# A change to a kernel

A Trainium2 kernel in Tile. Each change is traced through the code before it is run; then its result is given, and at the end why.

## The inputs

From the reference program:

~~~python
D_MODEL = 2048
BATCH = 1
SEQ = 256
DEPTH = 1
DA_HEADS = 8
DA_HEAD_DIM = 64
DA_V_DIM = 2 * DA_HEAD_DIM
NSA_HEADS = 16
NSA_KV_GROUPS = 4
NSA_HEADS_PER_GROUP = NSA_HEADS // NSA_KV_GROUPS
NSA_HEAD_DIM = 64
CMP_BLOCK = 32
CMP_STRIDE = 16
CMP_HIDDEN = 256
SLC_BLOCK = 64
SLC_TOPK = 16
N_LOCAL_BLOCKS = 2
WINDOW = 512
Q_BLOCK = 128
REL_BUCKETS = 32
REL_MAX_DIST = 128
REL_HEADS = DA_HEADS + NSA_HEADS
PEER_HEADS = 8
PEER_NKEYS = 128
PEER_EXPERTS = PEER_NKEYS * PEER_NKEYS
PEER_KEY_DIM = 128
PEER_TOPK = 16
PEER_CHUNK = 128
DN_ALPHA = (2 * DEPTH) ** 0.25
DN_BETA = (8 * DEPTH) ** -0.25
LN_EPS = 1e-5
NEG = -1e30
FORCE_SCORE = 1e4
DA_QK_W = DA_HEADS * 2 * DA_HEAD_DIM
DA_V_W = DA_HEADS * DA_V_DIM
NSA_Q_W = NSA_HEADS * NSA_HEAD_DIM
NSA_KV_W = NSA_KV_GROUPS * NSA_HEAD_DIM
NSA_GATE_W = 3 * NSA_HEADS
IN_SIZES = (DA_QK_W, DA_QK_W, DA_V_W, NSA_Q_W, NSA_KV_W, NSA_KV_W, NSA_KV_W, NSA_KV_W, NSA_KV_W, NSA_KV_W, NSA_GATE_W, D_MODEL, D_MODEL)
~~~

The reference program's inputs, by name, type and shape:

~~~text
x: float32 [1, 256, 2048]
w_in: float32 [1, 2048, 9776]
da_lam_q: float32 [1, 2, 64]
da_lam_k: float32 [1, 2, 64]
da_subln_g: float32 [1, 128]
cmp_pe_k: float32 [1, 32, 64]
cmp_w1_k: float32 [1, 2048, 256]
cmp_w2_k: float32 [1, 256, 64]
cmp_pe_v: float32 [1, 32, 64]
cmp_w1_v: float32 [1, 2048, 256]
cmp_w2_v: float32 [1, 256, 64]
w_branch_da: float32 [1, 1024, 2048]
w_branch_nsa: float32 [1, 1024, 2048]
w_out: float32 [1, 2048, 2048]
ln1_g: float32 [1, 2048]
ln1_b: float32 [1, 2048]
peer_wq: float32 [1, 2048, 1024]
peer_subkey1: float32 [1, 128, 64]
peer_subkey2: float32 [1, 128, 64]
peer_u: float32 [1, 16384, 2048]
peer_v: float32 [1, 16384, 2048]
ln2_g: float32 [1, 2048]
ln2_b: float32 [1, 2048]
rel_bias: float32 [32, 24]
~~~

## The kernel

This version passes the check below. Parts that the changes do not touch are left out, as marked.

~~~python
import math
from contextlib import ExitStack
import numpy as np
import concourse.bass as bass
import concourse.tile as tile
from concourse import mybir
from concourse._compat import with_exitstack
F32 = mybir.dt.float32
F32R = mybir.dt.float32r
U32 = mybir.dt.uint32
I32 = mybir.dt.int32
AF = mybir.ActivationFunctionType
OP = mybir.AluOpType
AX = mybir.AxisListType
PSUM = bass.MemoryType.PSUM
DRAM = bass.MemoryType.DRAM
S = 256
D = 2048
KT = 16
HALF = 1024
ALPHA = 2.0 ** 0.25
EPS = 1e-5
BIG = 3.0e38
NEG = -1e30
NCB = 15
NCAND = 50
I2 = 128
CHUNKS = (
# ... lines 29 to 34 left out
CAND_SEGS = ((0, 1, 16), (1, 1, 8), (2, 1, 5), (3, 1, 4), (4, 1, 3), (5, 3, 2), (8, 8, 1))
def dap(t, offset, ap):
    return bass.AP(tensor=t.tensor, offset=t.offset + offset, ap=ap)
class Stream:
    def __init__(self, nc, pool, nraw, nsplit):
        self.nc = nc
        self.pool = pool
        self.nraw = nraw
        self.nsplit = nsplit
        self.jobs = []
        self.raw = {}
        self.parts = {}
        self.loaded = 0
        self.split_to = 0
        self.pos = 0
    def add(self, src, width, kind="split", dest=None):
        self.jobs.append((src, width, kind, dest))
    def load_to(self, n):
        while self.loaded < min(n, len(self.jobs)):
            src, width, _, _ = self.jobs[self.loaded]
            t = self.pool.tile([128, HALF], F32, name="raw", bufs=self.nraw)
            self.nc.sync.dma_start(t[:, :width], src)
            self.raw[self.loaded] = t
            self.loaded += 1
    def split_upto(self, n):
        while self.split_to < min(n, len(self.jobs)):
            i = self.split_to
            self.load_to(i + 1)
            _, width, kind, dest = self.jobs[i]
            if kind == "split":
                raw = self.raw.pop(i)
                hi = self.pool.tile([128, HALF], F32R, name="hi", bufs=self.nsplit)
                lo = self.pool.tile([128, HALF], F32R, name="lo", bufs=self.nsplit)
                hv, lv = hi[:, :width], lo[:, :width]
                self.nc.scalar.copy(hv, raw[:, :width])
                self.nc.vector.tensor_tensor(lv, raw[:, :width], hv.bitcast(F32), op=OP.subtract)
                self.parts[i] = (hi, lo)
            elif kind == "dest":
                raw = self.raw.pop(i)
                hv, lv = dest()
                self.nc.scalar.copy(hv, raw[:, :width])
                self.nc.vector.tensor_tensor(lv, raw[:, :width], hv.bitcast(F32), op=OP.subtract)
                self.parts[i] = None
            else:
                self.parts[i] = (self.raw.pop(i),)
            self.split_to += 1
    def take(self):
        i = self.pos
        self.pos += 1
        self.split_upto(i + 1)
        return self.parts.pop(i)
    def ahead(self):
        self.load_to(self.pos + self.nraw)
        self.split_upto(self.pos + self.nsplit - 1)
        self.load_to(self.pos + self.nraw + self.nsplit - 2)
@with_exitstack
def block_kernel(ctx, tc, x, xT, w_in, rel_bias, onehot, lamq, lamk, subln_g, pe, w1, w2k, w2v, cmask,
                 wbda, wbnsa, wout, ln1_gT, ln1_bT, ln1_g, ln1_b, wq, subk, u, v, ln2_g, ln2_b, out):
    nc = tc.nc
    V, A, PE, GP = nc.vector, nc.scalar, nc.tensor, nc.gpsimd
    ctx.enter_context(tc.manual_schedule())
    const = ctx.enter_context(tc.tile_pool(name="const", bufs=1))
    stream = ctx.enter_context(tc.tile_pool(name="stream", bufs=3))
    dram = ctx.enter_context(tc.tile_pool(name="dram", bufs=1, space=DRAM))
    psctx = ExitStack()
    ps = psctx.enter_context(tc.tile_pool(name="ps", bufs=1, space=PSUM))
    W = Stream(nc, stream, 3, 3)
    deferred = []
    slots = []
    state = {"c": 0.0}
    def flush():
        for f in deferred:
            f()
        deferred.clear()
    def step(fn):
        part = W.take()
        flush()
        state["c"] = min(state["c"] + 1.0, 2.0)
        post = None
        while slots and state["c"] > 0 and post is None:
            cost, pre, post = slots.pop(0)
            state["c"] -= cost
            if pre:
                pre()
        W.ahead()
        fn(*(part or ()))
        if post:
            post()
    def drain():
        flush()
        while slots:
            _, pre, post = slots.pop(0)
            if pre:
                pre()
            if post:
                post()
            flush()
    def bg(cost, pre, post=None):
        slots.append((cost, pre, post))
    def bank(name, bufs):
        return ps.tile([128, 512], F32, name=name, bufs=bufs)
    def mm(o, a, b, start, stop):
        PE.matmul(o, a, b, start=start, stop=stop, skip_group_check=True)
    ident = const.tile([128, 128], F32, name="ident")
# ... lines 139 to 141 left out
    iota = const.tile([128, 128], F32, name="iota")
    GP.iota(iota, pattern=[[1, 128]], base=0, channel_multiplier=0, allow_small_or_imprecise_dtypes=True)
    eps = const.tile([128, 1], F32, name="eps")
    V.memset(eps, EPS)
    bias_d = dram.tile([24, 383], F32, name="bias_d")
    skew_d = dram.tile([24, 128, 383], F32, name="skew_d")
    h_d = dram.tile([128, 2, D], F32, name="h_d")
    act_d = dram.tile([I2 // 2, 128, 512], F32, name="act_d")
    pL = ExitStack()
    lp = pL.enter_context(tc.tile_pool(name="lp", bufs=1))
    pX = ExitStack()
    xp = pX.enter_context(tc.tile_pool(name="xp", bufs=1))
    pA = ExitStack()
    xhi = xp.tile([128, KT, S], F32R, name="xhi")
    xlo = xp.tile([128, KT, S], F32R, name="xlo")
    def x_job(j):
        W.add(dap(xT, j * 1024, [[KT * S, 128], [1, 1024]]), 1024, "dest",
              lambda: [t[:, 4 * j:4 * j + 4, :].rearrange("p a b -> p (a b)") for t in (xhi, xlo)])
    plan = []
    off = 0
    for name, form, width in CHUNKS:
# ... lines 163 to 169 left out
        if name == "qn0":
            for kv in range(2):
                for j in range(4):
                    W.add(dap(w1, (kv * 4 + j) * 128 * 1024, [[1024, 128], [1, 1024]]), 1024, "raw")
                    plan.append(("w1", None, kv, j, 0))
    for n in range(4):
        for br, wt in ((0, wbda), (1, wbnsa)):
            for j in range(4):
                W.add(dap(wt, (n * 4 + j) * 128 * 1024, [[1024, 128], [1, 1024]]), 1024)
    hold = {}
    for n in range(4):
        for j in range(8):
            W.add(dap(wout, (n * 8 + j) * 128 * 1024, [[1024, 128], [1, 1024]]), 1024,
                  *(("dest", lambda j=j: hold[j]) if n == 3 else ()))
    for n in range(2):
        for j in range(8):
            W.add(dap(wq, (n * 8 + j) * 128 * 1024, [[1024, 128], [1, 1024]]), 1024)
    for i2 in range(I2):
        for j in range(2):
            W.add(dap(u, i2 * 128 * 2048 + j * 1024, [[2048, 128], [1, 1024]]), 1024)
    W.load_to(3)
    ap_ = pA.enter_context(tc.tile_pool(name="attn", bufs=1))
    early = lp.tile([128, 8192], F32, name="gates")
    relb = ap_.tile([64, 24], F32, name="relb")
# ... lines 194 to 198 left out
    def bias_mm():
        bps = bank("lg", 2)
        PE.matmul(bps[0:24, 0:383], relb, oneh, start=True, stop=True)
        deferred.append(lambda: V.tensor_copy(brow, bps[0:24, 0:383]))
    def bias_skew(k):
        if k == 0:
            nc.sync.dma_start(bias_d, brow)
        else:
            nc.sync.dma_start(skew_d[6 * k - 6:6 * k],
                              dap(bias_d, 383 * 6 * (k - 1), [[383, 6], [0, 128], [1, 383]]))
    for _ in range(12):
# ... lines 210 to 213 left out
        bg(4, lambda k=k: bias_skew(k))
    def bcast(dst, src, n):
        GP.dma_start(dst, dap(src, 0, [[0, 128], [1, n]]))
    lq = early[:, 768:896]
    lk = early[:, 896:1024]
    gsub = ap_.tile([128, 128], F32, name="gsub")
# ... lines 220 to 222 left out
    cm = ap_.tile([128, 2, 2, NCB], F32, name="cm")
    GP.dma_start(cm, cmask)
    pet = ap_.tile([128, 2, 16], F32, name="pet")
    GP.dma_start(pet, pe)
    w2ks = ap_.tile([128, 2, 128], F32, name="w2ks")
    w2vs = ap_.tile([128, 2, 64], F32, name="w2vs")
# ... lines 229 to 231 left out
    nlam = ap_.tile([128, 1], F32, name="nlam")
    lsum = ap_.tile([128, 2], F32, name="lsum")
    lam_init = 0.8 - 0.6 * math.exp(0.0)
    def lam():
        V.tensor_tensor(lq, lq, lk, op=OP.mult)
        V.tensor_reduce(out=lsum, in_=lq.rearrange("p (a b) -> p a b", a=2), op=OP.add, axis=AX.X)
        A.activation(lsum, lsum, AF.Exp)
        V.tensor_tensor(nlam, lsum[:, 1:2], lsum[:, 0:1], op=OP.subtract)
        V.tensor_scalar(nlam, nlam, -lam_init, None, op0=OP.add)
    bg(1, lam)
    qdT = ap_.tile([128, 8, S], F32, name="qdT")
    kdT = ap_.tile([128, 8, S], F32, name="kdT")
    qnT = ap_.tile([128, 8, S], F32, name="qnT")
    vd = ap_.tile([128, 2, 1024], F32, name="vd")
    ksT = ap_.tile([128, 2, 2, S], F32, name="ksT")
    kwT = ap_.tile([128, 2, 2, S], F32, name="kwT")
    vm = ap_.tile([128, 2, 560], F32, name="vm")
    cT = early[:, 1024:2048].rearrange("p (a s) -> p a s", a=4)
    AT = [early[:, 2048 + 1024 * i:2048 + 1024 * i + 960].rearrange("p (a g c) -> p a g c", a=16, g=4)
          for i in range(2)]
    gt = {}
    hidK = ap_.tile([128, 2, 4, NCB], F32, name="hidK")
    hidV = ap_.tile([128, 2, 4, 4, 32], F32, name="hidV")
    kcT = ap_.tile([128, 4, NCB], F32, name="kcT")
    vcb = ap_.tile([128, 4, 256], F32, name="vcb")
    on = lp.tile([128, 2, D], F32, name="r1")
    o_sb = on[:, :, 0:1024]
    n_sb = on[:, :, 1024:2048]
    gsig = ap_.tile([128, 2, 48], F32, name="gsig")
    GP.memset(hidV, 0.0)
    GP.memset(vcb, 0.0)
    def evac_T(name, acc):
        for b in range(2):
# ... lines 265 to 269 left out
            elif name in ("kd0", "kd1"):
                k = 4 * int(name[2]) + 2 * b
                A.copy(kdT[:, k:k + 2, :], src)
            elif name[0] == "g":
                if not gt:
                    gt["g"] = lp.tile([128, 32, S], F32, name="gates")
                k = 4 * int(name[1]) + 2 * b
                A.copy(gt["g"][:, k:k + 2, :], src)
            elif name == "kk":
                dst = ksT if b == 0 else kwT
                A.copy(dst[:, :, 0, :], src)
                V.tensor_copy(dst[0:64, :, 1, :], src[64:128])
                V.tensor_copy(dst[64:128, :, 1, :], src[0:64])
            else:
                A.copy(cT[:, 2 * b:2 * b + 2, :], src)
        if name == "cc":
            build_AT()
    def evac_N(name, width, acc):
        for t in range(2):
            dst = vd if name[1] == "d" else vm
            k = int(name[2]) * width
            A.copy(dst[:, t, k:k + width], acc[t][:, :width])
        if name == "vm1":
            A.activation(gsig, vm[:, :, 512:560], AF.Exp, scale=-1.0)
            V.tensor_scalar(gsig, gsig, 1.0, None, op0=OP.add)
            V.reciprocal(gsig, gsig)
    def build_AT():
        for kv in range(2):
            for g in range(4):
                src = cT[64 * (g % 2):64 * (g % 2) + 64, 2 * kv + g // 2, :]
                for jj in range(2):
                    s = bass.AP(tensor=src.tensor, offset=src.offset + jj,
                                ap=[list(src.ap[0]), [2, 16], [16, NCB]])
                    V.tensor_tensor(AT[kv][64 * jj:64 * jj + 64, :, g, :], s,
                                    pet[64 * jj:64 * jj + 64, kv, :, None].to_broadcast([64, 16, NCB]), op=OP.add)
    tbs = {}
    def load_tb(h):
        if h < 24 and h not in tbs:
            t = ap_.tile([128, S], F32, name="tb", bufs=4)
            GP.dma_start(t, dap(skew_d, h * 128 * 383 + 127, [[382, 128], [1, S]]))
            tbs[h] = t
    units = [("da", h) for h in range(8)] + [(br, h) for h in range(16) for br in ("slc", "win")]
    ust = {}
    def u_logits(un):
        kind, h = un
        st = ust[un] = {}
        if kind == "da":
            load_tb(h)
# ... lines 318 to 337 left out
    def u_softmax(un):
        kind, h = un
        st = ust[un]
# ... lines 341 to 343 left out
        nm = ap_.tile([128, 4], F32, name="nm", bufs=3)
        sm = ap_.tile([128, 4], F32, name="sm", bufs=6)
        st["P"] = []
        for m, lg in enumerate(st["lg"]):
            P = ap_.tile([128, 384], F32, name="P", bufs=4)
# ... lines 349 to 355 left out
        rs = ap_.tile([128, 4], F32, name="rs", bufs=6)
        V.reciprocal(rs[:, 0:2 * n], sm[:, 0:2 * n])
        if kind == "da":
            c = ap_.tile([128, 2], F32, name="cda", bufs=3)
# ... lines 360 to 373 left out
    def u_trans(un):
        st = ust[un]
        tp = bank("tp", 1)
        P = st["P"][0]
        for b in range(3):
            PE.transpose(tp[:, 128 * b:128 * b + 128], P[:, 128 * b:128 * b + 128], ident)
        st["tp"] = tp
    def u_evac(un):
        st = ust[un]
        wt = ap_.tile([128, 384], F32, name="wt", bufs=3)
        if un[1] % 2 == 0:
            A.copy(wt, st["tp"][:, 0:384])
        else:
            V.tensor_copy(wt, st["tp"][:, 0:384])
        st["wt"] = wt
    def u_pv(un):
        kind, h = un
        st = ust[un]
        if kind == "da":
            n, vv, c0 = 128, vd, h * 128
        else:
            n, vv, c0 = 64, vm, (0 if kind == "slc" else 256) + (h // 4) * 64
        pv = bank("pv", 1)
        wt = st["wt"]
        mm(pv[:, n:2 * n], wt[:, 0:128], vv[:, 0, c0:c0 + n], True, False)
        mm(pv[:, n:2 * n], wt[:, 128:256], vv[:, 1, c0:c0 + n], False, True)
        mm(pv[:, 0:n], wt[:, 256:384], vv[:, 0, c0:c0 + n], True, True)
        st["pv"] = pv
    def u_out(un):
        kind, h = un
        st = ust.pop(un)
        rs, pv = st["rs"], st["pv"]
        for t in range(2):
            r = rs[:, 1 - t:2 - t]
            if kind == "da":
                V.tensor_scalar(o_sb[:, t, h * 128:h * 128 + 128], pv[:, t * 128:t * 128 + 128], r, None, op0=OP.mult)
            else:
                d = n_sb[:, t, h * 64:h * 64 + 64]
                V.scalar_tensor_tensor(d, pv[:, t * 64:t * 64 + 64], r, d, op0=OP.mult, op1=OP.add)
    def pipeline(us, pace):
        n = len(us)
        for k in range(n + 5):
            def pre(k=k):
                if 0 <= k - 1 < n:
                    u_softmax(us[k - 1])
                if 0 <= k - 3 < n:
                    u_evac(us[k - 3])
                if 0 <= k - 5 < n:
                    u_out(us[k - 5])
            def post(k=k):
                if 0 <= k < n:
                    u_logits(us[k])
                if 0 <= k - 2 < n:
                    u_trans(us[k - 2])
                if 0 <= k - 4 < n:
                    u_pv(us[k - 4])
            bg(pace, pre, post)
    def da_finish():
        sq = ap_.tile([128, 2, 1024], F32, name="vd")
        ss = ap_.tile([128, 2, 8], F32, name="ss")
        V.tensor_tensor(sq, o_sb, o_sb, op=OP.mult)
        V.tensor_reduce(out=ss, in_=sq.rearrange("p t (h e) -> p t h e", h=8), op=OP.add, axis=AX.X)
        A.activation(ss, ss, AF.Sqrt, scale=1.0 / 128.0, bias=eps)
        V.reciprocal(ss, ss)
        V.tensor_scalar(ss, ss, 1.0 - lam_init, None, op0=OP.mult)
        for t in range(2):
            ov = o_sb[:, t, :].rearrange("p (h e) -> p h e", h=8)
            V.tensor_tensor(ov, ov, ss[:, t, :, None].to_broadcast([128, 8, 128]), op=OP.mult)
            V.tensor_tensor(ov, ov, gsub[:, None, :].to_broadcast([128, 8, 128]), op=OP.mult)
    def to_T(src, hi, lo):
        def part(b):
            tp = bank("tp", 1)
            for a in range(2):
                for t in range(2):
                    PE.transpose(tp[:, 256 * a + 128 * t:256 * a + 128 * t + 128],
                                 src[:, t, (2 * b + a) * 128:(2 * b + a) * 128 + 128], ident)
            def ev():
                tv = tp.rearrange("p (a s) -> p a s", a=2)
                A.copy(hi[:, 2 * b:2 * b + 2, :], tv)
                V.tensor_tensor(lo[:, 2 * b:2 * b + 2, :], tv, hi[:, 2 * b:2 * b + 2, :].bitcast(F32),
                                op=OP.subtract)
            deferred.append(ev)
        return part
    hps = {}
    def w1_step(kv, j, raw):
        if j == 0:
            hps[kv] = bank("acc", 4)
        wv = raw.rearrange("p (a n) -> p a n", a=4)
        for a in range(4):
            jt = 4 * j + a
            for b in range(2):
                mm(hps[kv][:, 64 * b:64 * b + 60], wv[:, a, 128 * b:128 * b + 128],
                   AT[kv][:, jt, :, :], jt == 0 and b == 0, jt == 15)
        if j == 3:
            deferred.append(lambda: w1_evac(kv))
    def w1_evac(kv):
        src = hps[kv][:, 0:128].rearrange("p (b n) -> p b n", b=2)[:, :, 0:60]
        if kv == 0:
            A.activation(hidK, src.rearrange("p b (g c) -> p b g c", g=4), AF.Gelu_apprx_tanh)
        else:
            hv = ap_.tile([128, 2, 60], F32, name="hv")
            A.activation(hv, src, AF.Gelu_apprx_tanh)
            for b in range(2):
                V.tensor_copy(hidV[:, b, :, :, 0:NCB],
                              hv[:, b, :].rearrange("p (g c) -> p g c", g=4)[:, :, None, :]
                              .to_broadcast([128, 4, 4, NCB]))
# ... lines 480 to 486 left out
        def ev():
            V.tensor_copy(kcT, p[:, 0:60].rearrange("p (g c) -> p g c", g=4))
            for r in range(4):
                V.tensor_copy(vcb[32 * r:32 * r + 32, :, 64 * r:64 * r + 64],
                              p[32 * r:32 * r + 32, 64:320].rearrange("p (g d) -> p g d", g=4))
        deferred.append(ev)
    cst = {}
    def cmp_logits():
        lgs = []
        for o in range(2):
            lg = bank("lg", 2)
            for t in range(2):
                for hp in range(8):
                    h = 2 * hp + o
                    mm(lg[:, t * 128 + hp * 16:t * 128 + hp * 16 + NCB],
                       qnT[64 * o:64 * o + 64, hp, t * 128:t * 128 + 128],
                       kcT[64 * o:64 * o + 64, h // 4, :], True, True)
            lgs.append(lg)
        cst["lg"] = lgs
    def cmp_softmax():
        Pc = ap_.tile([128, 2, 16, 32], F32, name="Pc")
        GP.memset(Pc, 0.0)
        mx = ap_.tile([128, 2, 16], F32, name="cmx")
# ... lines 510 to 529 left out
    def cmp_trans(t):
        tp = bank("tp", 1)
        for b in range(4):
            PE.transpose(tp[:, 128 * b:128 * b + 128],
                         cst["P"][:, t, 4 * b:4 * b + 4, :].rearrange("p a b -> p (a b)"), ident)
        def ev():
            cw = ap_.tile([128, 512], F32, name="cw")
            A.copy(cw, tp)
            cst["w"] = cw
        deferred.append(ev)
    def cmp_pv(t, b):
        pv = bank("pv", 1)
        for a in range(2):
            g = 2 * b + a
            mm(pv[:, 256 * a:256 * a + 256], cst["w"][:, 128 * g:128 * g + 128], vcb[:, g, :], True, True)
        def ev():
            V.tensor_tensor(n_sb[:, t, 512 * b:512 * b + 512].rearrange("p (h d) -> p h d", h=8),
                            pv.rearrange("p (h d) -> p h d", h=8),
                            cst["r"][:, t, 8 * b:8 * b + 8, None].to_broadcast([128, 8, 64]), op=OP.mult)
        deferred.append(ev)
    parts = {}
    def parts_of(nm, tags):
        parts[nm] = [ap_.tile([128, 8, S], F32R, name=tag) for tag in tags]
    acc = {}
    for name, form, width, j, _ in plan:
        if name == "x":
            step(lambda: None)
            continue
        if name == "w1":
            step(lambda raw, kv=width, jj=j: w1_step(kv, jj, raw))
            continue
        if name == "cc" and j == 1:
            pipeline(units[:8], 3)
            bg(3, da_finish)
            bg(1, lambda: parts_of("a", ("qdT", "kdT")))
            for b in range(4):
                bg(1, None, lambda b=b: to_T(o_sb, *parts["a"])(b))
        if name == "g0" and j == 0:
            bg(1, None, cmp_kv)
            bg(1, None, cmp_logits)
            bg(3, cmp_softmax)
            for t in range(2):
                bg(1, None, lambda t=t: cmp_trans(t))
                for b in range(2):
                    bg(1, None, lambda t=t, b=b: cmp_pv(t, b))
            pipeline(units[8:], 1)
            bg(1, lambda: parts_of("n", ("qnT", "vd")))
            for b in range(4):
                bg(1, None, lambda b=b: to_T(n_sb, *parts["n"])(b))
        if form == "T":
            def fn(hi, lo, j=j):
                hv = hi.rearrange("p (a n) -> p a n", a=2)
                lv = lo.rearrange("p (a n) -> p a n", a=2)
                if j == 0:
                    acc["b"] = [bank("acc", 4) for _ in range(2)]
                for a in range(2):
                    k = 2 * j + a
                    for cb in range(4):
                        o = acc["b"][cb // 2][:, 256 * (cb % 2):256 * (cb % 2) + 256]
                        cs = slice(128 * cb, 128 * cb + 128)
                        mm(o, hv[:, a, cs], xhi[:, k, :], k == 0 and cb % 2 == 0, False)
                        mm(o, hv[:, a, cs], xlo[:, k, :], False, False)
                        mm(o, lv[:, a, cs], xhi[:, k, :], False, k == 15)
# ... lines 593 to 595 left out
        else:
            def fn(hi, lo, j=j, width=width):
                hv = hi[:, :2 * width].rearrange("p (a n) -> p a n", a=2)
                lv = lo[:, :2 * width].rearrange("p (a n) -> p a n", a=2)
                if j == 0:
                    acc["b"] = [bank("acc", 4) for _ in range(2)]
                for a in range(2):
                    k = 2 * j + a
                    for t in range(2):
                        o = acc["b"][t][:, :width]
                        ts = slice(128 * t, 128 * t + 128)
                        mm(o, xhi[:, k, ts], hv[:, a, :], k == 0, False)
                        mm(o, xhi[:, k, ts], lv[:, a, :], False, False)
                        mm(o, xlo[:, k, ts], hv[:, a, :], False, k == 15)
            step(fn)
            if j == 7:
                deferred.append(lambda name=name, width=width, b=acc["b"]: evac_N(name, width, b))
    gates = gt["g"]
    mhi = xp.tile([128, KT, S], F32R, name="xhi")
    mlo = xp.tile([128, KT, S], F32R, name="xlo")
    def merge(n, bk):
        for b in range(2):
            k = 4 * n + 2 * b
            gd = gates[:, k:k + 2, :]
            gn = gates[:, 16 + k:18 + k, :]
            A.activation(gd, gd, AF.Sigmoid)
            A.activation(gn, gn, AF.Sigmoid)
            V.tensor_tensor(gd, bk[0][b].rearrange("p (a s) -> p a s", a=2), gd, op=OP.mult)
            V.tensor_tensor(gn, bk[1][b].rearrange("p (a s) -> p a s", a=2), gn, op=OP.mult)
            V.tensor_tensor(gd, gd, gn, op=OP.add)
            A.copy(mhi[:, k:k + 2, :], gd)
            V.tensor_tensor(mlo[:, k:k + 2, :], gd, mhi[:, k:k + 2, :].bitcast(F32), op=OP.subtract)
    for n in range(4):
        bk = [[bank("acc", 4) for _ in range(2)] for _ in range(2)]
        for br in range(2):
            if n == 0 and br == 1:
                drain()
            shi, slo = parts["a" if br == 0 else "n"]
            for j in range(4):
                def fn(hi, lo, j=j, br=br):
                    hv = hi.rearrange("p (a n) -> p a n", a=2)
                    lv = lo.rearrange("p (a n) -> p a n", a=2)
                    for a in range(2):
                        k = 2 * j + a
                        for cb in range(4):
                            o = bk[br][cb // 2][:, 256 * (cb % 2):256 * (cb % 2) + 256]
                            cs = slice(128 * cb, 128 * cb + 128)
                            mm(o, hv[:, a, cs], shi[:, k, :], k == 0 and cb % 2 == 0, False)
                            mm(o, hv[:, a, cs], slo[:, k, :], False, False)
                            mm(o, lv[:, a, cs], shi[:, k, :], False, k == 7)
                step(fn)
        deferred.append(lambda n=n, bk=bk: merge(n, bk))
    flush()
    pA.close()
    r1 = lp.tile([128, 2, D], F32, name="r1")
    xt = lp.tile([128, 2, D], F32, name="gates")
    for t in range(2):
        GP.dma_start(xt[:, t, :], x[t])
    st1 = const.tile([128, 2, 4, 6], F32, name="st")
    pH = ExitStack()
    hp = pH.enter_context(tc.tile_pool(name="hold", bufs=1))
    for j in range(8):
        hold[j] = [hp.tile([128, HALF], F32R, name=f"h{x}{j}") for x in "hl"]
    g1T = const.tile([128, KT], F32, name="g1T")
    b1T = const.tile([128, KT], F32, name="b1T")
    GP.dma_start(g1T, ln1_gT)
    GP.dma_start(b1T, ln1_bT)
    def residual(r, st, h, bk, t, n):
        d = r[:, t, n * 512:n * 512 + 512]
        V.scalar_tensor_tensor(d, h[:, t, n * 512:n * 512 + 512], ALPHA, bk, op0=OP.mult, op1=OP.add)
        V.bn_stats(out=st[:, t, n, :], in_=d)
    for n in range(4):
        bk = [bank("acc", 4) for _ in range(2)]
        def out_mm(j, hi, lo, ts_, bk=bk):
            hv = hi.rearrange("p (a n) -> p a n", a=2)
            lv = lo.rearrange("p (a n) -> p a n", a=2)
            for a in range(2):
                k = 2 * j + a
                for t in ts_:
                    ts = slice(128 * t, 128 * t + 128)
                    mm(bk[t], mhi[:, k, ts], hv[:, a, :], k == 0, False)
                    mm(bk[t], mhi[:, k, ts], lv[:, a, :], False, False)
                    mm(bk[t], mlo[:, k, ts], hv[:, a, :], False, k == 15)
        for j in range(8):
            if n < 3:
                step(lambda hi, lo, j=j: out_mm(j, hi, lo, (0, 1)))
            else:
                step(lambda j=j: out_mm(j, *hold[j], (0,)))
        if n < 3:
            deferred.append(lambda n=n, bk=bk: [residual(r1, st1, xt, bk[t], t, n) for t in range(2)])
    flush()
    def stats(st, t):
        mv = const.tile([128, 2], F32, name="mv", bufs=2)
        rstd = const.tile([128, 1], F32, name="rstd", bufs=2)
        V.bn_aggr(out=mv, in_=st[:, t, :, :].rearrange("p a b -> p (a b)"))
        A.activation(rstd, mv[:, 1:2], AF.Sqrt, bias=eps)
        V.reciprocal(rstd, rstd)
        return mv, rstd
    def norm(t):
        residual(r1, st1, xt, bk[t], t, 3)
        mv, rstd = stats(st1, t)
        for n in range(4):
            d = r1[:, t, n * 512:n * 512 + 512]
            V.tensor_scalar(d, d, mv[:, 0:1], rstd, op0=OP.subtract, op1=OP.mult)
    for j in range(8):
        out_mm(j, *hold[j], (1,))
    norm(0)
    pH.close()
    pX.close()
    pY = ExitStack()
    yp = pY.enter_context(tc.tile_pool(name="yp", bufs=1, side="right"))
    yhi = yp.tile([128, KT, S], F32R, name="yhi")
    ylo = yp.tile([128, KT, S], F32R, name="ylo")
    slotT = yp.tile([128, 3, S], F32, name="slotT")
    pT = ExitStack()
    tk = pT.enter_context(tc.tile_pool(name="tk", bufs=1))
    def y_parts(t):
        for c in range(4):
            tp = bank(*(("lg", 2) if c < 2 else ("tp", 1) if c == 2 else ("pv", 1)))
            for a in range(4):
                PE.transpose(tp[:, 128 * a:128 * a + 128], r1[:, t, (4 * c + a) * 128:(4 * c + a) * 128 + 128], ident)
            yt = tk.tile([128, 4, 128], F32, name="yt", bufs=2)
            for a in range(4):
                k = 4 * c + a
                i = tp[:, 128 * a:128 * a + 128]
                if a < 2:
                    V.tensor_scalar(yt[:, a, :], i, g1T[:, k:k + 1], b1T[:, k:k + 1], op0=OP.mult, op1=OP.add)
                else:
                    A.activation(yt[:, a, :], i, AF.Identity, scale=g1T[:, k:k + 1], bias=b1T[:, k:k + 1])
            h, l = [y[:, 4 * c:4 * c + 4, 128 * t:128 * t + 128] for y in (yhi, ylo)]
            A.copy(h, yt)
            V.tensor_tensor(l, yt, h.bitcast(F32), op=OP.subtract)
    y_parts(0)
    norm(1)
    y_parts(1)
    gb = lp.tile([128, 2, D], F32, name="gates")
    GP.dma_start(gb[:, 0, :], dap(ln1_g, 0, [[0, 128], [1, D]]))
    GP.dma_start(gb[:, 1, :], dap(ln1_b, 0, [[0, 128], [1, D]]))
    sk = tk.tile([128, 256], F32, name="sk")
# ... lines 735 to 737 left out
    sc = tk.tile([128, 2, 8, 256], F32, name="sc")
    vv = tk.tile([128, 2, 8, 2, 16], F32, name="vv")
    ix = tk.tile([128, 2, 8, 2, 16], U32, name="ix")
    ixf = tk.tile([128, 2, 8, 2, 16], F32, name="ixf")
    cand = tk.tile([128, 2, 8, NCAND], F32, name="cand")
    cid = tk.tile([128, 2, 8, NCAND], F32, name="cid")
    best = tk.tile([128, 2, 8, 16], F32, name="best")
    pos = tk.tile([128, 2, 8, 16], U32, name="pos")
    posf = tk.tile([128, 2, 8, 16], F32, name="posf")
    eid = tk.tile([128, 2, 8, 16], F32, name="eid")
    eidi = tk.tile([128, 2, 8, 16], I32, name="eidi")
    sel = tk.tile([128, 3, 2, 128], F32, name="sel")
    gsum = tk.tile([128, 2, 8], F32, name="gsum")
    qts = {}
    def h_rows(t, n):
        d = r1[:, t, n * 1024:n * 1024 + 1024]
        V.tensor_tensor(d, d, gb[:, 0, n * 1024:n * 1024 + 1024], op=OP.mult)
        V.tensor_tensor(d, d, gb[:, 1, n * 1024:n * 1024 + 1024], op=OP.add)
        GP.dma_start(h_d[:, t, n * 1024:n * 1024 + 1024], d)
    def q_evac(c, bk):
        qts[c] = tk.tile([128, 4, S], F32, name="qt", bufs=2)
        for b in range(2):
            A.copy(qts[c][:, 2 * b:2 * b + 2, :], bk[b].rearrange("p (a s) -> p a s", a=2))
    def scores(h):
        lg = bank("lg", 2)
        for t in range(2):
            mm(lg[:, 256 * t:256 * t + 256], qts[h // 4][:, h % 4, 128 * t:128 * t + 128], sk, True, True)
        deferred.append(lambda: A.copy(sc[:, :, h, :], lg.rearrange("p (t n) -> p t n", t=2)))
    def top16(items):
        for src, o, i in items:
            V.max(out=o[:, 0:8], in_=src)
        ws = []
        for src, o, i in items:
            V.max_index(out=i[:, 0:8], in_max=o[:, 0:8], in_values=src)
            w = tk.tile([128, 128], F32, name="wk", bufs=4)[:, 0:src.shape[-1]]
            V.match_replace(out=w, in_to_replace=o[:, 0:8], in_values=src, imm_value=-BIG)
            ws.append(w)
        for (src, o, i), w in zip(items, ws):
            V.max(out=o[:, 8:16], in_=w)
        for (src, o, i), w in zip(items, ws):
            V.max_index(out=i[:, 8:16], in_max=o[:, 8:16], in_values=w)
    def key_top(h, t):
        top16([(sc[:, t, h, 128 * b:128 * b + 128], vv[:, t, h, b, :], ix[:, t, h, b, :]) for b in range(2)])
# ... lines 781 to 783 left out
        for src, dst in ((vv, cand), (ixf, cid)):
# ... lines 785 to 797 left out
    def cand_top(t, h):
        top16([(cand[:, t, k, :], best[:, t, k, :], pos[:, t, k, :]) for k in (h, h + 1)])
    def pick(t, h):
        if h == 0:
            V.tensor_copy(posf[:, t], pos[:, t])
        eq = tk.tile([128, 16, NCAND], F32, name="eq", bufs=2)
        V.tensor_tensor(eq, iota[:, None, 0:NCAND].to_broadcast([128, 16, NCAND]),
                        posf[:, t, h, :, None].to_broadcast([128, 16, NCAND]), op=OP.is_equal)
        V.tensor_tensor(eq, eq, cid[:, t, h, None, :].to_broadcast([128, 16, NCAND]), op=OP.mult)
        V.tensor_reduce(out=eid[:, t, h, :], in_=eq, op=OP.add, axis=AX.X)
# ... lines 808 to 811 left out
        V.tensor_reduce(out=gsum[:, t], in_=g, op=OP.add, axis=AX.X)
# ... lines 813 to 817 left out
        V.tensor_single_scalar(ei, ei, 7, op=OP.arith_shift_right)
        V.tensor_copy(sel[:, 0, t, :], ei)
        V.scalar_tensor_tensor(sel[:, 1, t, :], sel[:, 0, t, :], -128.0, e, op0=OP.mult, op1=OP.add)
    def sel_T(t):
        tp = bank("tp", 1)
        for c in range(3):
            PE.transpose(tp[:, 128 * c:128 * c + 128], sel[:, c, t, :], ident)
        deferred.append(lambda: A.copy(slotT[:, :, 128 * t:128 * t + 128],
                                       tp[:, 0:384].rearrange("p (c s) -> p c s", c=3)))
# ... lines 827 to 829 left out
    for c in range(2):
        bk = [bank("acc", 4) for _ in range(2)]
        for j in range(8):
            def fn(hi, lo, j=j):
                hv = hi.rearrange("p (a n) -> p a n", a=2)
                lv = lo.rearrange("p (a n) -> p a n", a=2)
                for a in range(2):
                    k = 2 * j + a
                    for cb in range(4):
                        o = bk[cb // 2][:, 256 * (cb % 2):256 * (cb % 2) + 256]
                        cs = slice(128 * cb, 128 * cb + 128)
                        mm(o, hv[:, a, cs], yhi[:, k, :], k == 0 and cb % 2 == 0, False)
                        mm(o, hv[:, a, cs], ylo[:, k, :], False, False)
                        mm(o, lv[:, a, cs], yhi[:, k, :], False, k == 15)
            step(fn)
        deferred.append(lambda c=c, bk=bk: q_evac(c, bk))
# ... lines 846 to 851 left out
        bg(2.5, lambda t=t: cands(t))
# ... lines 853 to 856 left out
        bg(1.5, lambda t=t: gate(t))
        bg(0.5, None, lambda t=t: sel_T(t))
    gs = {"done": False}
    pG = ExitStack()
    def open_G():
        pT.close()
        pL.close()
        gp = pG.enter_context(tc.tile_pool(name="gp", bufs=1))
        gs["gp"] = gp
        gs["G"] = gp.tile([128, I2, S], F32, name="G")
    def g_onehot(q):
        pair = []
        for t in range(4 * q, 4 * q + 4):
            oa = yp.tile([128, 128], F32, name="oa", bufs=5)
            ob = yp.tile([128, 128], F32, name="ob", bufs=5)
            V.tensor_scalar(oa, iota, slotT[:, 0, t:t + 1], None, op0=OP.is_equal)
            V.tensor_scalar(ob, iota, slotT[:, 1, t:t + 1], slotT[:, 2, t:t + 1], op0=OP.is_equal, op1=OP.mult)
            pair.append((oa, ob))
        gs[q] = pair
    def g_mm(q):
        gps = bank("lg", 2)
        for k, (oa, ob) in enumerate(gs.pop(q)):
            mm(gps[:, 128 * k:128 * k + 128], oa, ob, True, True)
        def ev():
            A.copy(gs["G"][:, :, 4 * q:4 * q + 4], gps.rearrange("p (t i) -> p i t", t=4))
            if q == 63:
                gs["done"] = True
        deferred.append(ev)
    bg(0.1, open_G)
    for q in range(64):
        bg(1.6, lambda q=q: g_onehot(q), lambda q=q: g_mm(q))
    spilled = []
    NP = I2 // 2
    for p in range(NP):
        bk = bank("acc", 4)
        for b in range(2):
            for j in range(2):
                def fn(hi, lo, b=b, j=j):
                    hv = hi.rearrange("p (a n) -> p a n", a=8)
                    lv = lo.rearrange("p (a n) -> p a n", a=8)
                    o = bk[:, 256 * b:256 * b + 256]
                    for a in range(8):
                        k = 8 * j + a
                        mm(o, hv[:, a, :], yhi[:, k, :], k == 0 and b == 0, False)
                        mm(o, hv[:, a, :], ylo[:, k, :], False, False)
                        mm(o, lv[:, a, :], yhi[:, k, :], False, k == 15)
                step(fn)
        def ev(p=p, bk=bk):
            act = yp.tile([128, 512], F32, name="act", bufs=1)
            A.activation(act, bk, AF.Gelu_apprx_tanh)
            if gs["done"]:
                g = gs["G"][:, 2 * p:2 * p + 2, :].rearrange("p a s -> p (a s)")
                V.tensor_tensor(g, act, g, op=OP.mult)
            else:
                GP.dma_start(act_d[p], act)
                spilled.append(p)
        deferred.append(ev)
    drain()
    psctx.close()
    pY.close()
    G = gs["G"]
    vorder = [p for p in range(NP) if p not in spilled] + spilled
# ... lines 919 to 922 left out
    vps = ctx.enter_context(tc.tile_pool(name="vps", bufs=1, space=PSUM))
    wp = ctx.enter_context(tc.tile_pool(name="wp", bufs=1, side="right"))
    acc = [[vps.tile([128, 512], F32, name=f"o{t}{c}") for c in range(4)] for t in range(2)]
    back = {}
    wsp = {}
    def reload(n):
        if n < NP and vorder[n] in spilled:
            t = wp.tile([128, 512], F32, name="back", bufs=3)
            GP.dma_start(t, act_d[vorder[n]])
            back[n] = t
    def wsplit(n):
        if n >= NP:
            return
        p = vorder[n]
        g = G[:, 2 * p:2 * p + 2, :].rearrange("p a s -> p (a s)")
        if n in back:
            V.tensor_tensor(g, back.pop(n), g, op=OP.mult)
        whi = wp.tile([128, 512], F32R, name="whi", bufs=3)
        wlo = wp.tile([128, 512], F32R, name="wlo", bufs=3)
        A.copy(whi, g)
        V.tensor_tensor(wlo, g, whi.bitcast(F32), op=OP.subtract)
        wsp[n] = (whi, wlo)
# ... lines 945 to 947 left out
    for n in range(NP):
        reload(n + 2)
        bg(0, lambda n=n: wsplit(n + 1))
        whi, wlo = wsp.pop(n)
        for b in range(2):
            for j in range(2):
                def fn(hi, lo, b=b, j=j):
                    first = n == 0 and b == 0
                    last = n == NP - 1 and b == 1
                    for t in range(2):
                        ws = slice(256 * b + 128 * t, 256 * b + 128 * t + 128)
                        for c in range(2):
                            mm(acc[t][2 * j + c], whi[:, ws], hi[:, 512 * c:512 * c + 512], first, False)
                        for c in range(2):
                            mm(acc[t][2 * j + c], whi[:, ws], lo[:, 512 * c:512 * c + 512], False, False)
                        for c in range(2):
                            mm(acc[t][2 * j + c], wlo[:, ws], hi[:, 512 * c:512 * c + 512], False, last)
                step(fn)
    pG.close()
    fp = ctx.enter_context(tc.tile_pool(name="fp", bufs=1))
    hb = fp.tile([128, 2, D], F32, name="hb")
    r2 = fp.tile([128, 2, D], F32, name="r2")
    g2 = fp.tile([128, 2, D], F32, name="g2")
# ... lines 971 to 973 left out
    st2 = const.tile([128, 2, 4, 6], F32, name="st")
# ... lines 975 to 985 left out
_SHAPE = (1, 256, 2048)
def _tiles(w, width):
    w = np.asarray(w)
    K, N = w.shape
    return w.reshape(K // 256, 2, 128, N // width, width).transpose(3, 0, 2, 1, 4).reshape(-1)
def _buckets():
    n = np.maximum(255 - np.arange(383), 0)
    nf = np.maximum(n, 1).astype(np.float32)
    large = 16 + (np.log(nf / np.float32(16)) / np.float32(math.log(8)) * np.float32(16)).astype(np.int32)
    b = np.where(n < 16, n, np.minimum(large, 31))
    e = np.zeros((64, 383), np.float32)
    valid = 255 - np.arange(383) >= 0
    e[b[valid], np.arange(383)[valid]] = 1.0
    e[32, ~valid] = 1.0
    return e
def _cmask():
    q = np.arange(256).reshape(2, 128)
    ok = (np.arange(NCB)[None, None, :] * 16 + 31) <= q[:, :, None]
    m = np.stack([np.where(ok, 0.0, NEG), ok.astype(np.float64)], axis=2)
    return np.ascontiguousarray(m.transpose(1, 0, 2, 3)).astype(np.float32)
# ... lines 1006 to 1010 left out
    qd, kd, vd, qn, kc, vc, ks, vs, kw, vw, gbr, gda, gnsa = c
# ... lines 1012 to 1047 left out
_ARGS = ["x", "xT", "w_in", "rel_bias", "onehot", "lamq", "lamk", "subln_g", "pe", "w1", "w2k", "w2v", "cmask",
         "wbda", "wbnsa", "wout", "ln1_gT", "ln1_bT", "ln1_g", "ln1_b", "wq", "subk", "u", "v", "ln2_g", "ln2_b"]
def kernel(**inputs):
# ... lines 1051 to 1055 left out
    for name in _ARGS:
        a = np.ascontiguousarray(laid[name])
        arrays[f"in_{name}_dram"] = a
        args.append(nc.dram_tensor(f"in_{name}_dram", a.shape, mybir.dt.from_np(a.dtype), kind="ExternalInput").ap())
    args.append(nc.dram_tensor("out_0_dram", (2, 128, D), F32, kind="ExternalOutput").ap())
# ... lines 1061 to 1065 left out
~~~

## The check

Each version is built for the chip and then run in the instruction-level simulator with its race detector on. The run must end, and the outputs must be finite and agree with the reference within bounds. A version can fail by a data race, a semaphore race, a deadlock, NaN or inf, wrong values, a read of memory that it has not written, or a refusal by the build. The simulator fills memory that was never written with NaN and refuses most reads of bytes that still belong to an earlier tile. Tile gives a tile its slot at its first write; tiles of one tag take their slots in the order in which the code first writes them, while other ready work may be reordered; a deadlock over slots is found when the kernel is built.

## Change 1, to the kernel above

~~~diff
--- before.py
+++ after.py
@@ -180,7 +180,7 @@
     for n in range(4):
         for j in range(8):
             W.add(dap(wout, (n * 8 + j) * 128 * 1024, [[1024, 128], [1, 1024]]), 1024,
-                  *(("dest", lambda j=j: hold[j]) if n == 3 else ()))
+                  *(("dest", lambda j=j: hold[j]) if n == 3 and j >= 4 else ()))
     for n in range(2):
         for j in range(8):
             W.add(dap(wq, (n * 8 + j) * 128 * 1024, [[1024, 128], [1, 1024]]), 1024)
@@ -283,7 +283,8 @@
             else:
                 A.copy(cT[:, 2 * b:2 * b + 2, :], src)
         if name == "cc":
-            build_AT()
+            for i, (kv, g) in enumerate([(kv, g) for kv in range(2) for g in range(4)]):
+                slots.insert(2 * i, (0.6, lambda kv=kv, g=g: build_AT(kv, g), None))
     def evac_N(name, width, acc):
         for t in range(2):
             dst = vd if name[1] == "d" else vm
@@ -293,15 +294,12 @@
             A.activation(gsig, vm[:, :, 512:560], AF.Exp, scale=-1.0)
             V.tensor_scalar(gsig, gsig, 1.0, None, op0=OP.add)
             V.reciprocal(gsig, gsig)
-    def build_AT():
-        for kv in range(2):
-            for g in range(4):
-                src = cT[64 * (g % 2):64 * (g % 2) + 64, 2 * kv + g // 2, :]
-                for jj in range(2):
-                    s = bass.AP(tensor=src.tensor, offset=src.offset + jj,
-                                ap=[list(src.ap[0]), [2, 16], [16, NCB]])
-                    V.tensor_tensor(AT[kv][64 * jj:64 * jj + 64, :, g, :], s,
-                                    pet[64 * jj:64 * jj + 64, kv, :, None].to_broadcast([64, 16, NCB]), op=OP.add)
+    def build_AT(kv, g):
+        src = cT[64 * (g % 2):64 * (g % 2) + 64, 2 * kv + g // 2, :]
+        for jj in range(2):
+            s = bass.AP(tensor=src.tensor, offset=src.offset + jj, ap=[list(src.ap[0]), [2, 16], [16, NCB]])
+            V.tensor_tensor(AT[kv][64 * jj:64 * jj + 64, :, g, :], s,
+                            pet[64 * jj:64 * jj + 64, kv, :, None].to_broadcast([64, 16, NCB]), op=OP.add)
     tbs = {}
     def load_tb(h):
         if h < 24 and h not in tbs:
@@ -429,17 +427,28 @@
                     u_pv(us[k - 4])
             bg(pace, pre, post)
     def da_finish():
-        sq = ap_.tile([128, 2, 1024], F32, name="vd")
-        ss = ap_.tile([128, 2, 8], F32, name="ss")
-        V.tensor_tensor(sq, o_sb, o_sb, op=OP.mult)
-        V.tensor_reduce(out=ss, in_=sq.rearrange("p t (h e) -> p t h e", h=8), op=OP.add, axis=AX.X)
-        A.activation(ss, ss, AF.Sqrt, scale=1.0 / 128.0, bias=eps)
-        V.reciprocal(ss, ss)
-        V.tensor_scalar(ss, ss, 1.0 - lam_init, None, op0=OP.mult)
-        for t in range(2):
+        st = {}
+        def squares(t):
+            if t == 0:
+                st["sq"] = ap_.tile([128, 2, 1024], F32, name="vd")
+                st["ss"] = ap_.tile([128, 2, 8], F32, name="ss")
+            sq = st["sq"][:, t, :]
+            V.tensor_tensor(sq, o_sb[:, t, :], o_sb[:, t, :], op=OP.mult)
+            V.tensor_reduce(out=st["ss"][:, t, :], in_=sq.rearrange("p (h e) -> p h e", h=8), op=OP.add, axis=AX.X)
+        def rms():
+            ss = st["ss"]
+            A.activation(ss, ss, AF.Sqrt, scale=1.0 / 128.0, bias=eps)
+            V.reciprocal(ss, ss)
+            V.tensor_scalar(ss, ss, 1.0 - lam_init, None, op0=OP.mult)
+        def scale(t):
             ov = o_sb[:, t, :].rearrange("p (h e) -> p h e", h=8)
-            V.tensor_tensor(ov, ov, ss[:, t, :, None].to_broadcast([128, 8, 128]), op=OP.mult)
+            V.tensor_tensor(ov, ov, st["ss"][:, t, :, None].to_broadcast([128, 8, 128]), op=OP.mult)
             V.tensor_tensor(ov, ov, gsub[:, None, :].to_broadcast([128, 8, 128]), op=OP.mult)
+        bg(2, lambda: squares(0))
+        bg(2, lambda: squares(1))
+        bg(1, rms)
+        bg(2, lambda: scale(0))
+        bg(2, lambda: scale(1))
     def to_T(src, hi, lo):
         def part(b):
             tp = bank("tp", 1)
@@ -560,7 +569,7 @@
             continue
         if name == "cc" and j == 1:
             pipeline(units[:8], 3)
-            bg(3, da_finish)
+            da_finish()
             bg(1, lambda: parts_of("a", ("qdT", "kdT")))
             for b in range(4):
                 bg(1, None, lambda b=b: to_T(o_sb, *parts["a"])(b))
@@ -613,39 +622,45 @@
     gates = gt["g"]
     mhi = xp.tile([128, KT, S], F32R, name="xhi")
     mlo = xp.tile([128, KT, S], F32R, name="xlo")
-    def merge(n, bk):
+    def merge_a(n, bk):
         for b in range(2):
-            k = 4 * n + 2 * b
-            gd = gates[:, k:k + 2, :]
-            gn = gates[:, 16 + k:18 + k, :]
+            gd = gates[:, 4 * n + 2 * b:4 * n + 2 * b + 2, :]
             A.activation(gd, gd, AF.Sigmoid)
-            A.activation(gn, gn, AF.Sigmoid)
-            V.tensor_tensor(gd, bk[0][b].rearrange("p (a s) -> p a s", a=2), gd, op=OP.mult)
-            V.tensor_tensor(gn, bk[1][b].rearrange("p (a s) -> p a s", a=2), gn, op=OP.mult)
-            V.tensor_tensor(gd, gd, gn, op=OP.add)
-            A.copy(mhi[:, k:k + 2, :], gd)
-            V.tensor_tensor(mlo[:, k:k + 2, :], gd, mhi[:, k:k + 2, :].bitcast(F32), op=OP.subtract)
+            V.tensor_tensor(gd, bk[b].rearrange("p (a s) -> p a s", a=2), gd, op=OP.mult)
+    def merge_b(n, bk, b):
+        k = 4 * n + 2 * b
+        gd = gates[:, k:k + 2, :]
+        gn = gates[:, 16 + k:18 + k, :]
+        A.activation(gn, gn, AF.Sigmoid)
+        V.tensor_tensor(gn, bk[b].rearrange("p (a s) -> p a s", a=2), gn, op=OP.mult)
+        V.tensor_tensor(gd, gd, gn, op=OP.add)
+        A.copy(mhi[:, k:k + 2, :], gd)
+        V.tensor_tensor(mlo[:, k:k + 2, :], gd, mhi[:, k:k + 2, :].bitcast(F32), op=OP.subtract)
     for n in range(4):
-        bk = [[bank("acc", 4) for _ in range(2)] for _ in range(2)]
         for br in range(2):
+            bk = [bank("acc", 4) for _ in range(2)]
             if n == 0 and br == 1:
                 drain()
             shi, slo = parts["a" if br == 0 else "n"]
             for j in range(4):
-                def fn(hi, lo, j=j, br=br):
+                def fn(hi, lo, j=j):
                     hv = hi.rearrange("p (a n) -> p a n", a=2)
                     lv = lo.rearrange("p (a n) -> p a n", a=2)
                     for a in range(2):
                         k = 2 * j + a
                         for cb in range(4):
-                            o = bk[br][cb // 2][:, 256 * (cb % 2):256 * (cb % 2) + 256]
+                            o = bk[cb // 2][:, 256 * (cb % 2):256 * (cb % 2) + 256]
                             cs = slice(128 * cb, 128 * cb + 128)
                             mm(o, hv[:, a, cs], shi[:, k, :], k == 0 and cb % 2 == 0, False)
                             mm(o, hv[:, a, cs], slo[:, k, :], False, False)
                             mm(o, lv[:, a, cs], shi[:, k, :], False, k == 7)
                 step(fn)
-        deferred.append(lambda n=n, bk=bk: merge(n, bk))
-    flush()
+            if br == 0:
+                bg(1, lambda n=n, bk=bk: merge_a(n, bk))
+            else:
+                for b in range(2):
+                    bg(1.5, lambda n=n, bk=bk, b=b: merge_b(n, bk, b))
+    drain()
     pA.close()
     r1 = lp.tile([128, 2, D], F32, name="r1")
     xt = lp.tile([128, 2, D], F32, name="gates")
@@ -654,7 +669,7 @@
     st1 = const.tile([128, 2, 4, 6], F32, name="st")
     pH = ExitStack()
     hp = pH.enter_context(tc.tile_pool(name="hold", bufs=1))
-    for j in range(8):
+    for j in range(4, 8):
         hold[j] = [hp.tile([128, HALF], F32R, name=f"h{x}{j}") for x in "hl"]
     g1T = const.tile([128, KT], F32, name="g1T")
     b1T = const.tile([128, KT], F32, name="b1T")
@@ -677,7 +692,7 @@
                     mm(bk[t], mhi[:, k, ts], lv[:, a, :], False, False)
                     mm(bk[t], mlo[:, k, ts], hv[:, a, :], False, k == 15)
         for j in range(8):
-            if n < 3:
+            if n < 3 or j < 4:
                 step(lambda hi, lo, j=j: out_mm(j, hi, lo, (0, 1)))
             else:
                 step(lambda j=j: out_mm(j, *hold[j], (0,)))
@@ -697,24 +712,28 @@
         for n in range(4):
             d = r1[:, t, n * 512:n * 512 + 512]
             V.tensor_scalar(d, d, mv[:, 0:1], rstd, op0=OP.subtract, op1=OP.mult)
-    for j in range(8):
-        out_mm(j, *hold[j], (1,))
+    W.split_upto(W.pos + 3)
     norm(0)
-    pH.close()
-    pX.close()
     pY = ExitStack()
     yp = pY.enter_context(tc.tile_pool(name="yp", bufs=1, side="right"))
     yhi = yp.tile([128, KT, S], F32R, name="yhi")
     ylo = yp.tile([128, KT, S], F32R, name="ylo")
     slotT = yp.tile([128, 3, S], F32, name="slotT")
-    pT = ExitStack()
-    tk = pT.enter_context(tc.tile_pool(name="tk", bufs=1))
-    def y_parts(t):
+    def y_trans(t):
+        tps = []
         for c in range(4):
             tp = bank(*(("lg", 2) if c < 2 else ("tp", 1) if c == 2 else ("pv", 1)))
             for a in range(4):
                 PE.transpose(tp[:, 128 * a:128 * a + 128], r1[:, t, (4 * c + a) * 128:(4 * c + a) * 128 + 128], ident)
-            yt = tk.tile([128, 4, 128], F32, name="yt", bufs=2)
+            tps.append(tp)
+        return tps
+    def y_parts(t, tps):
+        def sub(c, yt):
+            h, l = [y[:, 4 * c:4 * c + 4, 128 * t:128 * t + 128] for y in (yhi, ylo)]
+            V.tensor_tensor(l, yt, h.bitcast(F32), op=OP.subtract)
+        last = None
+        for c, tp in enumerate(tps):
+            yt = yp.tile([128, 4, 128], F32, name="yt", bufs=2)
             for a in range(4):
                 k = 4 * c + a
                 i = tp[:, 128 * a:128 * a + 128]
@@ -722,12 +741,22 @@
                     V.tensor_scalar(yt[:, a, :], i, g1T[:, k:k + 1], b1T[:, k:k + 1], op0=OP.mult, op1=OP.add)
                 else:
                     A.activation(yt[:, a, :], i, AF.Identity, scale=g1T[:, k:k + 1], bias=b1T[:, k:k + 1])
-            h, l = [y[:, 4 * c:4 * c + 4, 128 * t:128 * t + 128] for y in (yhi, ylo)]
-            A.copy(h, yt)
-            V.tensor_tensor(l, yt, h.bitcast(F32), op=OP.subtract)
-    y_parts(0)
+            A.copy(yhi[:, 4 * c:4 * c + 4, 128 * t:128 * t + 128], yt)
+            if last:
+                sub(*last)
+            last = (c, yt)
+        sub(*last)
+    for j in range(4, 7):
+        out_mm(j, *hold[j], (1,))
+    tps = y_trans(0)
+    out_mm(7, *hold[7], (1,))
+    y_parts(0, tps)
     norm(1)
-    y_parts(1)
+    y_parts(1, y_trans(1))
+    pH.close()
+    pX.close()
+    pT = ExitStack()
+    tk = pT.enter_context(tc.tile_pool(name="tk", bufs=1))
     gb = lp.tile([128, 2, D], F32, name="gates")
     GP.dma_start(gb[:, 0, :], dap(ln1_g, 0, [[0, 128], [1, D]]))
     GP.dma_start(gb[:, 1, :], dap(ln1_b, 0, [[0, 128], [1, D]]))
@@ -902,7 +931,7 @@
                         mm(o, lv[:, a, :], yhi[:, k, :], False, k == 15)
                 step(fn)
         def ev(p=p, bk=bk):
-            act = yp.tile([128, 512], F32, name="act", bufs=1)
+            act = yp.tile([128, 512], F32, name="yt", bufs=2)
             A.activation(act, bk, AF.Gelu_apprx_tanh)
             if gs["done"]:
                 g = gs["G"][:, 2 * p:2 * p + 2, :].rearrange("p a s -> p (a s)")
~~~

### Trace

Step 1. Inventory in diff order.
- Stream jobs for `wout`: kind "dest" only for n == 3, j >= 4.
- `evac_T("cc")`: eight `build_AT(kv, g)` entries of cost 0.6 inserted in `slots` at positions 0, 2, ..., 14.
- `build_AT`: takes kv, g; same reads of `cT`, `pet`, same writes of `AT`.
- `da_finish`: five background entries, tags "vd" and "ss".
- Merge: split into `merge_a` and `merge_b`; "acc" banks taken two at a time; `drain()` replaces `flush()`.
- `hold`: tiles for j = 4..7 only; the n = 3 loop uses both t for j < 4.
- Tail: `W.split_upto(W.pos + 3)`; "yp" opened before "hold" and "xp" close; `yt` moves from "tk" to "yp"; `y_trans` separated from `y_parts`; "tk" opened later.
- `act`: tag "act", bufs=1 becomes tag "yt", bufs=2 in "yp".

Step 2. Wout stream. Jobs j = 0..3 of n = 3 now have kind "split", so `take` returns `(hi, lo)`, and `step(lambda hi, lo, j=j: ...)` takes two arguments. Jobs 4..7 give None, `fn(*(part or ()))` passes nothing, and the lambda reads `hold[j]`. `ahead` splits two jobs beyond `pos`, so `dest()` for j = 4 is first called near job 26 of wout, after `hold` is filled. The shapes agree: HALF = 1024 in both.

Step 3. Are all terms of t = 1 still summed? With j = 0..3 both banks receive k = 0..7, start at k == 0. For j = 4..7 bank 0 is fed in the steps. Bank 1 is fed by `for j in range(4, 7)` and then `out_mm(7, *hold[7], (1,))`. Nothing restarts bank 1, and k = 15 ends it before `norm(1)`. Each chain has its own bank, so the Trainium skill's warning (PSUM page) about one group's first matmul clearing another's bits in the same bank and quadrant does not bite. Complete.

Step 4. Build of AT. The cc evacuation is deferred after j == 7 and flushed in the next step, before the slot loop. By then `slots` holds the 13 pipeline entries less a few popped, five `da_finish` entries, `parts_of` and four transposes, so the insert positions exist. Entry 4 (kv 0, g 3) has 3 * 3.6 = 10.8 of cost before it, entry 8 has 25.2. One unit is earned per step. The reader is `w1_step`, whose jobs follow the "qn0" chunk; kv = 1 starts four steps after kv = 0. The rows of CHUNKS that fix the distance from "cc" to "qn0" are left out, so whether 25 steps are available by then cannot be counted. If the gap were short, w1 would read unwritten bytes of `early`; this stays an open risk and is not a finding.

Step 5. `da_finish` split. `squares(0)` creates `sq` under "vd" after the last `u_out` of units[:8], and the last `u_pv` read of `vd` comes earlier in `slots`. Order of entries: squares 0, squares 1, rms, scale 0, scale 1, then `parts_of("a")` and the transposes. The inserted AT entries do not reorder these. `st["ss"]` has both t written before `rms`. Shapes: [128, 8] reduced from [128, 8, 128]. Sound.

Step 6. Merge and "acc" banks (4). For n = 0, br = 0 takes two tiles; `merge_a` is appended and then run by `drain()`, before br = 1. `parts["n"]` is looked up after that drain. With c = 2 at the next boundary, the two `merge_b` entries cost 1.5 each: 2, 0.5, -1, so both run in the first step of n = 1. The next steps restore c to 0, 1, 2, and `merge_a(1)` runs in the first br = 1 step. The br = 1 banks of n = 1 reuse those of n = 0, whose readers were issued four steps earlier. The middle trip n = 2 repeats this, and the last trip is finished by `drain()` before `pA.close()`. `merge_a` writes `gd` before `merge_b` adds `gn`. No bank waits on a reader that comes later in the code.

Step 7. `W.split_upto(W.pos + 3)`: after the last wout step `ahead` had split to pos + 2, so one more hi/lo pair is written. Three pairs are outstanding in nsplit = 3 slots; the previous holders, wout n = 3 j <= 3, were already consumed. The next `step` takes one and `ahead` asks for old pos + 3, already done. No slot cycle.

Step 8. PSUM in the tail. `y_trans(0)` holds lg 2, tp 1, pv 1; `y_parts(0, tps)` reads all four before `y_trans(1)` writes them again. In `y_parts`, `sub` for c is delayed by one, so two `yt` tiles are live; bufs=2, and the third's first write follows the first's `sub`. No cycle. `norm(0)` is issued before `y_trans(0)`, and Tile tracks the r1 dependency.

Step 9. Space while "yp" overlaps "xp" and "hold". stream 36 KiB, lp 32 + 16 = 48, xp 32, hold 4 * 2 * 4 = 32, yp 16 + 16 + 3 + 4 + 5 = 44, const about 1.5. Total about 193.5 KiB, under 208. This overlap fits.

Step 10. Space after `open_G`. "tk" and "lp" are closed, "yp" stays open until after the u loop. Before the change `yt` died with "tk"; now its two slots stay in "yp". In bytes per partition:
- G: 128 * 256 * 4 = 131072.
- stream: 9 * 4096 = 36864.
- yp: yhi 16384, ylo 16384, slotT 3072, oa 5 * 512 = 2560, ob 2560, yt 2 * 2048 = 4096; total 45056.
- const, padded to 32: ident 512, iota 512, eps 32, st 192, g1T 64, b1T 64, mv 64, rstd 64; total 1504.
Sum: 131072 + 36864 + 45056 + 1504 = 214496.

Step 11. Limit: the Trainium skill (SBUF page) gives 224 KiB active less 16 KiB of DMA descriptor scratch, about 208 KiB = 212992 bytes. The sum exceeds it by 1504 bytes. Cross-check on the former version: `act` took 1 * 2048 instead of 4096, so the sum was 212448, which fits with 544 bytes to spare. The count therefore agrees with the version that passes. Even without const the new sum is 212992, about the limit.

Step 12. Could anything printed free 2 KiB? `pH`, `pX`, `pT` and `pL` are already closed, `slotT`, `yhi` and `ylo` are needed by the G and u steps, and `pY.close()` comes after `drain()`. "yt" is one tag of 2 slots, at [128, 4, 128] and [128, 512] both 2048 bytes. Nothing does. The setup of `nc` in `kernel` is partly left out, so a smaller scratch cannot be excluded.

Step 13. Weighing. Arithmetic, chains, banks and slots hold; the AT distance is undecidable from the printed rows. The SBUF total with G is over the limit on every schedule and is met at the build, ahead of any run. The forecast is a refusal for lack of space when pool "gp" is placed beside "yp"; the main doubt is the exact usable size.

Verdict before the run: the build refuses it (chance of passing: 27 in 100).

### Result

The version was refused by the build.

~~~text
ValueError: Not enough space for pool "gp" with 128 kb per partition, max_allocated=0 in MemoryType.SB. There was 126.375 kb per partition left
  Pool allocated at kernel.py:893
  line 1091, in kernel: block_kernel(tc, *args)
~~~

## Trying a fix

Steps 10 and 11 found this: the two 2048-byte "yt" slots outlive the tail in "yp", so "gp" needs 128 kb and 126.375 kb were left. The tail's `yt` belongs in "hold", which closes before `open_G`; `act` gets its single slot back.

~~~diff
--- before.py
+++ after.py
@@ -734,5 +734,5 @@
         last = None
         for c, tp in enumerate(tps):
-            yt = yp.tile([128, 4, 128], F32, name="yt", bufs=2)
+            yt = hp.tile([128, 4, 128], F32, name="yt", bufs=2)
             for a in range(4):
                 k = 4 * c + a
@@ -932,5 +932,5 @@
                 step(fn)
         def ev(p=p, bk=bk):
-            act = yp.tile([128, 512], F32, name="yt", bufs=2)
+            act = yp.tile([128, 512], F32, name="act", bufs=1)
             A.activation(act, bk, AF.Gelu_apprx_tanh)
             if gs["done"]:
~~~

Pool "yp" shrinks by 2 KiB, which leaves 128.375 kb for the 128 kb of "gp". During the tail "hold" grows to 36 KiB and "yp" falls to 42, so the overlap totals about 195.5 KiB and fits. `pH.close()` follows both `y_parts` calls. The main remaining risk is a fault the build refusal hid, above all the distance from the queued `build_AT` entries to `w1_step`, which rests on left-out rows. Chance of passing: 80 in 100.

The patched version read memory that it had not written, or went out of bounds.

~~~text
RuntimeError: Attempt to read data for sbuf tensor gates_98 (id: 14) accessed memory that's partially uninitialized
~~~

### A second try, on top of the first

The first fault is gone: "gp" was placed, and one that the refusal hid now shows. `gates_98` is very likely `early`, the only "gates" tile read while only partly filled. `w1_step` reads all four g of `AT[kv]`, but `slots.insert(2 * i, ...)` puts three-unit pipeline entries between the builds: entry i waits behind 3.6 * i, so 10.8 for kv 0's last and 25.2 for kv 1's. One unit is earned per step, and only the eight "qn0" steps are sure to separate "cc" from w1. Step 4 left this distance open. All eight builds must come before w1. Inserted at `i`, they stand at the front and cost 4.8 together, still a slot entry each; forcing them inside `w1_step` would bunch them again.

~~~diff
--- before.py
+++ after.py
@@ -285,5 +285,5 @@
         if name == "cc":
             for i, (kv, g) in enumerate([(kv, g) for kv in range(2) for g in range(4)]):
-                slots.insert(2 * i, (0.6, lambda kv=kv, g=g: build_AT(kv, g), None))
+                slots.insert(i, (0.6, lambda kv=kv, g=g: build_AT(kv, g), None))
     def evac_N(name, width, acc):
         for t in range(2):
~~~

Even if a cost of 4 leaves `state["c"]` just above -4, the builds begin by the fourth step after the flush and end by the ninth, whose slot loop runs ahead of the first `w1_step`. The other entries keep their order; those that stood between builds move back by at most 4.8 units, well before `parts["a"]` is looked up. What remains is a further hidden fault in the merge or tail, and the left-out CHUNKS rows. Chance of passing: 85 in 100.

The patched version passed the check.

The run confirms that the two patches together cure both faults for the check; the patched version was not run on a chip. The second patch rests on left-out CHUNKS rows and the pass does not prove their order. In the second try, "All eight builds must come before w1" is too strict: the four of kv 1 need only come before the first `w1_step` with kv = 1. The patch gives up the second slot of `act` and the builds' place between pipeline entries. In the first cause, "so "gp" needs 128 kb" is false: `G` sets that need, and the slots only cut what is left.

## Why change 1 failed

A pool is placed only if its bytes fit beside every pool still open. In the earlier passing kernel `pT.close()` freed `yt` before `open_G` asked for `G`, and `act` had one slot. The message and the code decide the case; the Trainium skill's SBUF page agrees in size.

The second fault has its own rule: outside `drain()`, an entry in `slots` runs only when the costs ahead of it have been earned, and nothing ties it to its reader. A matmul traced before the builds reads bytes with no earlier write, so Tile has no write to make it wait for. Before the change `build_AT()` ran whole inside the deferred evacuation of "cc", flushed ahead of every later step.

On a chip. The build refuses this version, so no program exists and nothing reaches a chip.

The trace in hindsight. The forecast of a refusal was right, and step 10 decided it by summing the pools open at `open_G`. Step 11 is false where it says "exceeds it by 1504 bytes": the message gives 131072 - 129408 = 1664. Its "544 bytes to spare" for the former version is then likely 384. Against 212992 bytes the pools before `gp` would hold 83584, while step 10 summed 83424; the page's limit is only about 208 KiB. The result settles step 12's doubt about a smaller scratch. Step 4 named the risk to `AT` but called it "not a finding". The second run bore it out, and the patched version passes with the builds at the front. So step 13's "undecidable" left a real fault behind the refusal.

To carry over. When a change moves a tile to a longer-lived pool or raises its bufs, add up in bytes every pool still open when the largest later pool is allocated, not only where the tile is used. When it moves writes into a paced queue, check that the costs ahead of them are earned before the first reader is issued.
